# A change to a kernel

A Trainium2 kernel in raw Bass. Each change is traced through the code before it is run; then its result is given, and at the end why.

## The inputs

From the reference program:

~~~python
D_MODEL = 2048
BATCH = 1
SEQ = 512
DEPTH = 1
BLOCK = 128
ROPE_THETA = 10000.0
LN_EPS = 1e-5
A_HEADS = 16
A_KV_HEADS = 2
A_GROUP = A_HEADS // A_KV_HEADS
A_HEAD_DIM = 64
A_WINDOW = 128
A_WIDTH = A_HEADS * A_HEAD_DIM
A_KV_WIDTH = A_KV_HEADS * A_HEAD_DIM
B_PATTERNS = ((128, 1), (512, 4), (2048, 16))
B_N_GROUPS = len(B_PATTERNS)
B_HEADS_PER_GROUP = 4
B_HEAD_DIM = 128
B_GROUP_WIDTH = B_HEADS_PER_GROUP * B_HEAD_DIM
B_QKV_WIDTH = B_N_GROUPS * B_GROUP_WIDTH
B_OUT_WIDTH = B_GROUP_WIDTH
N_BRANCHES = 2
IN_SIZES = (A_WIDTH, A_KV_WIDTH, A_KV_WIDTH, A_WIDTH,
            B_QKV_WIDTH, B_QKV_WIDTH, B_QKV_WIDTH, B_OUT_WIDTH,
            D_MODEL, D_MODEL)
D_IN = sum(IN_SIZES)
IN_OFFSETS = tuple(int(o) for o in np.cumsum(IN_SIZES)[:-1])
DN_ALPHA = float((2 * DEPTH) ** 0.25)
DN_BETA = float((8 * DEPTH) ** -0.25)
kernel_name = "hybrid_swa_sink_dilated_gated_deepnorm"
_drawn_inputs = setup_inputs
def setup_inputs(seed: int = 0) -> dict:
    key = jax.random.key(seed)
    ks = jax.random.split(key, 10)
    x = jax.random.normal(ks[0], (BATCH, SEQ, D_MODEL), jnp.float32)
    positions = jnp.broadcast_to(jnp.arange(SEQ, dtype=jnp.int32)[None, :], (BATCH, SEQ))
    col_scale = np.concatenate([
        np.full((n,), DN_BETA if i in (2, 6) else 1.0, np.float32) for i, n in enumerate(IN_SIZES)])
    w_in = (jax.random.normal(ks[1], (DEPTH, D_MODEL, D_IN), jnp.float32)
            * (D_MODEL ** -0.5) * jnp.asarray(col_scale))
    b_gate = 0.01 * jax.random.normal(ks[2], (DEPTH, N_BRANCHES, D_MODEL), jnp.float32)
    sinks = 0.5 * jax.random.normal(ks[3], (DEPTH, A_HEADS), jnp.float32)
    w_pa = jax.random.normal(ks[4], (DEPTH, A_WIDTH, D_MODEL), jnp.float32) * (A_WIDTH ** -0.5) * DN_BETA
    w_pb = jax.random.normal(ks[5], (DEPTH, B_OUT_WIDTH, D_MODEL), jnp.float32) * (B_OUT_WIDTH ** -0.5) * DN_BETA
    w_out = jax.random.normal(ks[6], (DEPTH, D_MODEL, D_MODEL), jnp.float32) * (D_MODEL ** -0.5) * DN_BETA
    ln_g = 1.0 + 0.02 * jax.random.normal(ks[7], (DEPTH, D_MODEL), jnp.float32)
    ln_b = 0.02 * jax.random.normal(ks[8], (DEPTH, D_MODEL), jnp.float32)
    return {"x": x, "positions": positions, "w_in": w_in, "b_gate": b_gate, "sinks": sinks,
            "w_pa": w_pa, "w_pb": w_pb, "w_out": w_out, "ln_g": ln_g, "ln_b": ln_b}
def setup_inputs(seed=0):
    import zlib
    import numpy as np
    out = dict(_drawn_inputs(seed))
    spreads = {}
    factors = {'w_in': 3.684,
     'b_gate': 27.455,
     'sinks': 37.309,
     'w_pa': 5.534,
     'w_pb': 6.467,
     'w_out': 4.201,
     'ln_g': 7.989,
     'ln_b': 8.087}
    for name, (base, spread) in spreads.items():
        noise = np.random.default_rng([zlib.crc32(name.encode()), seed]).standard_normal(out[name].shape)
        drawn = base * np.exp(spread * noise) if base else spread * noise
        out[name] = __import__('jax').numpy.asarray(drawn.astype(out[name].dtype))
    for name, factor in factors.items():
        out[name] = (out[name] * factor).astype(out[name].dtype)
    return out
~~~

## The kernel

This version passes the check below. Parts that the changes do not touch are left out, as marked.

~~~python
from contextlib import ExitStack
import concourse.bass as bass
from concourse import mybir
F32 = mybir.dt.float32
F32R = mybir.dt.float32r
I32 = mybir.dt.int32
ALU = mybir.AluOpType
ACT = mybir.ActivationFunctionType
P = 128
SEQ = 512
D = 2048
NR = 4
KT = D // P
A_HEADS, A_KV, A_DH = 16, 2, 64
B_GROUPS, B_HEADS, B_DH = 3, 4, 128
A_WIDTH = A_HEADS * A_DH
KV_WIDTH = A_KV * A_DH
GW = B_HEADS * B_DH
QA = 0
KA = QA + A_WIDTH
GA = KA + 2 * KV_WIDTH
QB = GA + A_WIDTH
KB = QB + B_GROUPS * GW
VB = KB + B_GROUPS * GW
GB = VB + B_GROUPS * GW
MG = GB + GW
ALPHA = 2.0 ** 0.25
EPS = 1e-5
A_SCALE = A_DH ** -0.5
B_SCALE = B_DH ** -0.5
MASKED = -1.0e30
RING = 4
LOADS = 4
SLOT = 1024
PRO_JOBS = 12
A_ITERS, A_JOBS, A_UNITS = 4, 8, 8
B_JOBS, B_UNITS = 24, 4
M_ITERS, M_JOBS = 8, 12
O_ITERS, O_JOBS = 4, 8
WARM_UP = 40
AHEAD = 2
def job_a(i): return i * A_JOBS + PRO_JOBS
def job_b(h): return h * B_JOBS + (PRO_JOBS + A_ITERS * A_JOBS)
def job_m(n): return n * M_JOBS + (PRO_JOBS + A_ITERS * A_JOBS + B_HEADS * B_JOBS)
def job_o(n): return n * O_JOBS + (PRO_JOBS + A_ITERS * A_JOBS + B_HEADS * B_JOBS + M_ITERS * M_JOBS)
def fills_a(bank, i): return i
def fills_b(bank, h): return h * (3 if bank < 3 else 2) + fills_a(bank, A_ITERS)
def fills_m(bank, n): return n * 2 + fills_b(bank, B_HEADS)
def fills_o(bank, n): return n + fills_m(bank, M_ITERS)
def ropes_a(i, tile): return i * 2 + (1 + tile)
def ropes_b(h, tile): return h * 6 + (1 + 2 * A_ITERS + tile)
def unit_a(i): return i * A_UNITS
def unit_b(h): return h * B_UNITS + A_ITERS * A_UNITS
def stages(starts, usual, first=None):
    plan = {}
    for k, name in ((0, "normalise"), (2, "values"), (1, "turn_probs"), (3, "scores")):
        for u, start in enumerate(starts):
            late = (first if first and u == 0 else usual) + (0,)
            plan.setdefault(start + late[k], []).append((name, u))
    return plan
A_PLAN = stages([u * 3 for u in range(A_UNITS)], (2, 3, 5), (3, 5, 6))
B_PLAN = stages([1 + u * 5 for u in range(B_UNITS)], (3, 4, 7))
B_PLAN_MERGE = stages([u * 3 for u in range(B_UNITS)], (1, 2, 4))
def groups(spec, together=2):
    job = 0
    for g, (jobs, banks, *tail) in enumerate(spec):
        apart, last_banks = jobs - together, tail[0] if tail else banks
        blocks = [(q, bank, bank == banks[0], bank == banks[-1]) for q in range(apart) for bank in banks]
        blocks += [(q, bank, bank == last_banks[0], bank == last_banks[-1]) for bank in last_banks for q in range(apart, jobs)]
        for n, (q, bank, opens, _) in enumerate(blocks):
            yield job + q, g, q, bank, q == 0, q == jobs - 1, opens, n == 0 or blocks[n - 1][3]
        job += jobs
A_BLOCKS = list(groups([(8, (0, 1, 2, 3))]))
B_BLOCKS = list(groups([(8, (0, 1, 2)), (8, (3, 0, 1, 2), (0, 1, 2, 3)), (8, (0, 1, 2, 3))]))
ROPE_PLAN = {g + 1: (b[1], b[3]) for g, b in enumerate(B_BLOCKS) if b[5] and b[1] < 2 and b[3] < 3}
ROPE_PLAN_FIRST = {g + (2 if b[1] == 0 and b[3] < 2 else 1): (b[1], b[3])
                   for g, b in enumerate(B_BLOCKS) if b[5] and b[1] < 2 and b[3] < 3}
M_BLOCKS = list(groups([(4, (0, 1)), (4, (2, 3)), (2, (0, 1)), (2, (2, 3))], 1))
O_BLOCKS = list(groups([(8, (0, 1, 2, 3))], 1))
O_BLOCKS_LAST = list(groups([(8, (0, 1, 2, 3))], RING))
LN_SPLIT = (1024, 896, 896, 1408)
LN_FIRST = 1024
def build(nc, xT, x, pos, w_in, gate_bias, sinks, w_pa, w_pb, w_out, ln_g, ln_b, rope_rows, mask_a_in, mask_b_in, out):
    with ExitStack() as ctx:
        base = (nc.sbuf_base + 63) // 64 * 64
        fence = ctx.enter_context(nc.sbuf_tensor("arena", [P, (nc.sbuf_usable_end - base - 64) // 4], F32))
        del fence
        top = [base]
        def at(name, offset, shape, dt=F32):
            return nc.alloc_sbuf_tensor_at(name, shape, dt, offset=offset)
        def sb(name, shape, dt=F32):
            n = 4
            for s in shape[1:]:
                n *= s
            where, top[0] = top[0], top[0] + (n + 31) // 32 * 32
            assert top[0] <= nc.sbuf_usable_end
            return at(name, where, shape, dt)
        def sem(name):
            return ctx.enter_context(nc.semaphore(name))
# ... lines 100 to 102 left out
        og_at = top[0]
# ... lines 104 to 107 left out
        q_b, k_b = sb("q_b", [P, B_GROUPS, SEQ]), sb("k_b", [P, B_GROUPS, SEQ])
        branch_at = top[0]
        v_b = sb("v_b", [P, NR, B_GROUPS * B_DH])
        mask_b = sb("mask_b", [P, NR * SEQ + 2 * P])
        probs_b = sb("probs_b", [P, SEQ + 2 * P])
        gate_b = sb("gate_b", [P, SEQ])
        q_a = at("q_a", branch_at, [P, 2, SEQ])
        gate_a = at("gate_a", branch_at + 4096, [P, 2, SEQ])
        v_hi_a, v_lo_a = (at(n, branch_at + where, [P, 4, A_KV, P], F32R)
                          for n, where in (("v_hi_a", 8192), ("v_lo_a", 12288)))
        mask_a = at("mask_a", branch_at + 16384, [P, 2 * P])
        probsT_lo = at("probsT_lo", branch_at + 17408, [P, 4, P], F32R)
        probs_a = at("probs_a", shared_at + 6144, [P, 2, 2, 2 * P + 1])
        q_split = at("q_split", og_at + 8 * 2048, [P, 4, SEQ], F32R)
        k_hi_a, k_lo_a = (at(n, og_at + 4 * 12 * SEQ + 8 * 2048 + where, [P, A_KV, SEQ], F32R)
# ... lines 123 to 139 left out
        rope_col = sb("rope_col", [P, 2])
        gbias = sb("gbias", [P, 2 * KT])
        sink_row = sb("sink_row", [P, A_HEADS])
        sink_scaled, sink_now = sb("sink_scaled", [P, A_HEADS]), sb("sink_now", [P, 4])
        rowmax, negmax = sb("rowmax", [P, 2, 2]), sb("negmax", [P, 2, 2])
        denom, rdenom = sb("denom", [P, 2, 2]), sb("rdenom", [P, 2, 2])
        stats = sb("stats", [P, NR, O_ITERS, 6])
        variance, root, correction = sb("variance", [P, NR]), sb("root", [P, NR]), sb("correction", [P, NR])
        meanvar, rstd, shift = sb("meanvar", [P, NR, 2]), sb("rstd", [P, NR]), sb("shift", [P, NR])
        acc = [ctx.enter_context(nc.psum_tensor(f"acc{b}", [P, SEQ], F32)) for b in range(4)]
        ps_scores = ctx.enter_context(nc.psum_tensor("ps_scores", [P, 2 * SEQ], F32))
        ps_turn = ctx.enter_context(nc.psum_tensor("ps_turn", [P, SEQ], F32))
        ps_out = ctx.enter_context(nc.psum_tensor("ps_out", [P, SEQ], F32))
# ... lines 153 to 159 left out
        ident_step, table_step, table_arg, table_done = sem("ident_step"), sem("table_step"), sem("table_arg"), sem("table_done")
        sink_step, sink_set = sem("sink_step"), sem("sink_set")
        swapped, rope_parts, rope_done = sem("swapped"), sem("rope_parts"), sem("rope_done")
        v_out, v_turned, v_hi_ready, v_a_ready = sem("v_out"), sem("v_turned"), sem("v_hi_ready"), sem("v_a_ready")
        k_split, q_hi_done, q_ready = sem("k_split"), sem("q_hi_done"), sem("q_ready")
        sig_ready, rows_copied = sem("sig_ready"), sem("rows_copied")
        masked_ready = sem("masked_ready")
        scores_ready, rowmax_ready, negmax_ready = sem("scores_ready"), sem("rowmax_ready"), sem("negmax_ready")
        probs_ready, probsT_psum, probsT_ready = sem("probs_ready"), sem("probsT_psum"), sem("probsT_ready")
        probsT_rest, recip_ready, normalised = sem("probsT_rest"), sem("recip_ready"), sem("normalised")
        out_psum, out_gated = sem("out_psum"), sem("out_gated")
# ... lines 171 to 183 left out
        def by_block(t):
            return t.rearrange("p (b r j) -> p r b j", b=4, r=NR)
        def by_residue(t):
            return t.rearrange("p (r b j) -> p r b j", b=4, r=NR)
        def twice(t):
            return t.rearrange("p b v (c d) -> p (b v) c d", c=2)
        def turned_v():
            return ps_turn.rearrange("p (n d) -> p n d", d=A_DH).unsqueeze(2).to_broadcast([P, 8, 2, A_DH])
        def swap_place(first, group, tile):
            if first and group == 0 and tile > 0:
                return q_a[:, tile - 1, :]
            return shifted_odd[:] if (3 * group + tile) % 2 else shifted[:]
# ... lines 196 to 198 left out
            def job(n, first, off, pieces):
                slot = off % RING
                loads = reversed(list(pieces(raw[:, slot, :])))
                if not first:
                    sp.wait_ge(lo_done, n + (off - RING + 1 - PRO_JOBS + 4))
                for dst, src in loads:
                    sp.dma_start(dst, src).then_inc(raw_in[slot], 16)
            def wait_split(n):
                m, part = divmod(n, 3)
                if part == 0:
                    sp.wait_ge(lo_done, m + 1)
                else:
                    sp.wait_ge(x_lo_done, 2 * m + part)
            def halves(dst, src):
                return [(dst[h:h + P // 2], src[h:h + P // 2]) for h in (0, P // 2)]
            def load_a(i, q):
                def pieces(t):
                    for half, col in enumerate((QA, GA)):
                        for k in range(2):
                            c = 512 * half + 256 * k
                            src = w_in_v[:, 2 * q + k, col:col + A_WIDTH].rearrange("p (v c) -> p v c", v=A_KV)
                            yield (t[:, c:c + 256].rearrange("p (v c) -> p v c", v=A_KV), src[:, :, bass.ds(i * P, P)])
                return pieces
# ... lines 222 to 246 left out
            def load_o(n, q):
                return lambda t: [part for k in range(2)
                                  for part in halves(t[:, 512 * k:512 * k + 512], w_out_v[:, 2 * q + k, bass.ds(n * 512, 512)])]
# ... lines 250 to 270 left out
            def iter_a(i, done):
                for q in range(done, A_JOBS):
                    job(job_a(i), False, q, load_a(i, q))
            def iter_b(h, first):
                for k in range(B_JOBS):
                    job(job_b(h), False, k, load_b(h, k // 8, k % 8))
                    if first and k == 15:
                        sp.wait_ge(og_ready, 2 * A_ITERS)
                        sp.dma_start(mask_b[:], mask_b_in).then_inc(mask_b_in_sem, 16)
            def iter_m(n):
                for k in range(M_JOBS):
                    g, q = ((0, k) if k < 4 else (1, k - 4) if k < 8 else (2, k - 8) if k < 10 else (3, k - 10))
                    job(job_m(n), False, k, load_m(n, g, q))
# ... lines 284 to 316 left out
        def _(pool):
            nc.gpsimd.memset(ident[:], 0.0).then_inc(ident_step, 1)
            pool.wait_ge(ident_step, 1)
            nc.gpsimd.affine_select(out=ident[:], in_=ident[:], compare_op=ALU.not_equal, fill=1.0, base=0,
                                    pattern=[[-1, P]], channel_multiplier=1).then_inc(ident_step, 1)
            def low(dst, slot, hi, n):
                pool.wait_ge(hi_done, n + 1)
                left, right = slice(0, SLOT // 2), slice(SLOT // 2, SLOT)
                nc.gpsimd.tensor_tensor(dst[:, left], raw[:, slot, left], hi[:, left].bitcast(F32), ALU.subtract)
                nc.gpsimd.tensor_tensor(dst[:, right], raw[:, slot, right], hi[:, right].bitcast(F32), ALU.subtract)\
                    .then_inc(lo_done, 1)
# ... lines 328 to 333 left out
            for r in range(NR):
                columns = z[:, r, LN_SPLIT[r]:D]
                pool.wait_ge(centred, r + 1)
                nc.gpsimd.tensor_tensor(columns, columns, g_row[:, LN_SPLIT[r]:D], ALU.mult).then_inc(finished, 1)
                pool.wait_ge(finished, 2 * r + 1)
                nc.gpsimd.tensor_tensor(columns, columns, b_row[:, LN_SPLIT[r]:D], ALU.add).then_inc(finished, 1)
        @block.scalar
        def _(act):
            def high(n, off):
                s = off % RING
                act.wait_ge(raw_in[s], n * (16 * LOADS // RING) +
                            (16 * LOADS * (off // RING + 1) - 16 * (LOADS - 1) * PRO_JOBS // RING))
                act.wait_ge(slot_used, n + (off - 2 * RING - RING + 1))
                nc.scalar.activation(w_hi[:, s, :], raw[:, s, :], ACT.Copy).then_inc(hi_done, 1)
            def exps_a(u, a):
                lo, buf = P if u % 4 == 0 else 0, u % 2
                act.wait_ge(negmax_ready, a + 1)
                for hh in range(2):
                    s = probs_a[:, buf, hh, lo:2 * P + 1]
                    e = nc.scalar.activation(s, s, ACT.Exp, bias=negmax[:, buf, hh:hh + 1], scale=A_SCALE,
                                             accum_out=denom[:, buf, hh:hh + 1])
                e.then_inc(probs_ready, 1)
            def exps_b(u, a):
                act.wait_ge(negmax_ready, a + 1)
                nc.scalar.activation(probs_b[:], probs_b[:], ACT.Exp, bias=negmax[:, u % 2, 0:1], scale=B_SCALE,
                                     accum_out=denom[:, u % 2, 0:1]).then_inc(probs_ready, 1)
            def normalise_b(u, a):
                act.wait_ge(recip_ready, a + 1)
                nc.scalar.activation(probs_b[:], probs_b[:], ACT.Copy, scale=rdenom[:, u % 2, 0:1]).then_inc(normalised, 1)
            def probs_out(kind, u, a):
                act.wait_ge(probsT_psum, a + 1)
                if kind == "b" or u:
                    act.wait_ge(out_psum, a)
                c = 2 if kind == "a" and u % 4 == 0 else 0
                dst = (probsT_hi if kind == "a" else probsT)[:, c:4, :]
                src = ps_turn[:, c * P:4 * P].rearrange("p (c q) -> p c q", q=P)
                nc.scalar.activation(dst, src, ACT.Copy).then_inc(probsT_ready, 1)
            def q_high(i):
                act.wait_ge(rope_done, ropes_a(i, 2))
                for hh in range(2):
                    rows = slice(A_DH * hh, A_DH * hh + A_DH)
                    nc.scalar.activation(q_split[rows, 2 + hh, :], q_a[rows, 1, :], ACT.Copy).then_inc(q_hi_done, 1)
            def attend(kind, plan, g, first_unit, i, between=None):
                if kind == "a" and g == 4:
                    q_high(i)
                for stage, u in plan.get(g, ()):
                    if stage == "scores":
                        if between:
                            between()
                        (exps_a if kind == "a" else exps_b)(u, first_unit + u)
                    if stage == "normalise" and kind == "b":
                        normalise_b(u, first_unit + u)
                    if stage == "turn_probs":
                        probs_out(kind, u, first_unit + u)
            for n in range(PRO_JOBS):
                m, part = divmod(n, 3)
                act.wait_ge(raw_in[n % RING], 16 * (n // RING + 1))
                k = 4 * m + 2 * (part - 1)
                dst = w_hi[:, m, :] if part == 0 else x_hi[:, k:k + 2, :].rearrange("p k c -> p (k c)")
                nc.scalar.activation(dst, raw[:, n % RING, :], ACT.Copy).then_inc(hi_done, 1)
            for off in range(AHEAD):
                high(job_a(0), off)
            def swap_halves(dst, src, half, done):
                if not (isinstance(done, int) and done == 0):
                    act.wait_ge(rope_done, done)
                for k in range(P // half):
                    last = nc.scalar.activation(dst[half * k:half * (k + 1), :],
                                                src[half * (k ^ 1):half * ((k ^ 1) + 1), :], ACT.Copy)
                last.then_inc(swapped, 1)
            low_half, high_half = slice(0, P // 2), slice(P // 2, P)
            def sines_a():
                act.wait_ge(table_arg, 2)
                for rows in (low_half, high_half):
                    c = nc.scalar.activation(cos_a[rows, :], rest_cos[low_half, :], ACT.Sin)
                c.then_inc(table_done, 1)
                for rows in (low_half, high_half):
                    c = nc.scalar.activation(sin_a[rows, :], rest_sin[low_half, :], ACT.Sin, scale=rope_col[low_half, 1:2])
                c.then_inc(table_done, 1)
            def sines_b():
                for rows in (low_half, high_half):
                    c = nc.scalar.activation(cos_b[rows, :], rest_cos[high_half, :], ACT.Sin)
                c.then_inc(table_done, 1)
                for rows, sign in ((low_half, -1.0), (high_half, 1.0)):
                    c = nc.scalar.activation(sin_b[rows, :], rest_sin[high_half, :], ACT.Sin, scale=sign)
                c.then_inc(table_done, 1)
            def iter_a(i, with_attention):
                for g, (job, _, _, bank, _, last, opens, _) in enumerate(A_BLOCKS):
                    if with_attention:
                        attend("a", A_PLAN, g, unit_a(i - 1), i - 1)
                    if not with_attention and g == 2:
                        act.wait_ge(kv_full, 2)
                        nc.scalar.activation(by_block(vT_a[:]), by_residue(ps_out[:]), ACT.Copy).then_inc(v_out, 1)
                        swap_halves(shifted[:], ps_scores[:, 0:SEQ], 32, 0)
# ... lines 427 to 441 left out
                            act.wait_ge(og_ready, i * 2 + (bank - 3))
                        nc.scalar.activation(by_block(gate_a[:, bank - 2, :]), by_residue(acc[bank][:]), ACT.Sigmoid)\
                            .then_inc(sig_ready, 1)
                    if opens:
                        high(job_a(i), job + AHEAD)
            def swap_first():
                act.wait_ge(full[0], fills_b(0, 0) + 1)
                swap_halves(shifted[:], acc[0][:], 64, ropes_b(0, 0))
            def iter_b(h, first):
                for g, (job, group, _, bank, _, last, opens, _) in enumerate(B_BLOCKS):
# ... lines 452 to 463 left out
                    if last and group == 1 and bank == 3:
                        act.wait_ge(full[3], fills_b(3, h) + 1)
                        act.wait_ge(og_ready, h + 2 * A_ITERS)
                        nc.scalar.activation(gate_b[:], acc[3][:], ACT.Sigmoid).then_inc(sig_ready, 1)
                    if last and group == 2:
                        act.wait_ge(full[bank], fills_b(bank, h) + (3 if bank < 3 else 2))
# ... lines 470 to 492 left out
            def merged_high(lo, hi, ready):
                act.wait_ge(merged_ready, ready)
                act.wait_ge(full[3], fills_m(3, M_ITERS - 1) + 1)
                nc.scalar.activation(x_hi[:, lo:hi, :], merged[:, lo:hi, :], ACT.Copy).then_inc(merged_hi_ready, 1)
            def iter_o(n, last_iter):
                for g, (job, _, _, bank, _, last, opens, _) in enumerate(O_BLOCKS):
                    if opens and not (last_iter and job + AHEAD >= O_JOBS):
                        high(job_o(n), job + AHEAD)
# ... lines 501 to 532 left out
        def _(dve):
            step = [0]
            def chain(instruction):
                step[0] += 1
                instruction.then_inc(table_step, 1)
                dve.wait_ge(table_step, step[0])
# ... lines 539 to 544 left out
            def reduce_angle(dst, src, unit, offset):
                chain(nc.vector.tensor_scalar(turns[:], src, 1.0 / (two_pi * unit), offset, ALU.mult, ALU.add))
                chain(nc.vector.tensor_scalar(turns[:], turns[:], magic, -magic, ALU.add, ALU.add))
                for k, c in enumerate((c1, c2, c3)):
                    chain(nc.vector.scalar_tensor_tensor(dst, turns[:], -c * unit, src if k == 0 else dst,
                                                         ALU.mult, ALU.add))
            def x_low(e):
                n = 3 * (e // 2) + 1 + e % 2
                dve.wait_ge(hi_done, n + 1)
                lo, hi = (t[:, 2 * e:2 * e + 2, :].rearrange("p k c -> p (k c)") for t in (x_lo, x_hi))
                nc.vector.tensor_tensor(lo, raw[:, n % RING, :], hi.bitcast(F32), ALU.subtract).then_inc(x_lo_done, 1)
            for e in range(8):
                x_low(e)
# ... lines 558 to 561 left out
            for rest, turn in ((rest_cos, 0.25), (rest_sin, 0.0)):
                reduce_angle(rest[:], angle[:], 1.0, turn)
                chain(nc.vector.tensor_scalar(rest[:], rest[:], two_pi * turn, -pi, ALU.add, ALU.max))
                nc.vector.tensor_scalar(rest[:], rest[:], pi, None, ALU.min).then_inc(table_arg, 1)
            dve.wait_ge(small_in, 48)
            nc.vector.tensor_scalar(sink_scaled[:], sink_row[:], 1.0 / A_SCALE, None, ALU.mult).then_inc(sink_step, 1)
            dve.wait_ge(sink_step, 1)
            dve.wait_ge(table_done, 2)
            def rope(dst, swapped_src, src, src_full, src_free, filled, done, branch, cos, sin):
                to_order, from_order = (by_block, by_residue) if branch == "a" else (lambda t: t, lambda t: t)
                dve.wait_ge(src_full, filled)
                dve.wait_ge(swapped, done + 1)
                nc.vector.tensor_tensor(to_order(dst), from_order(src), from_order(cos[:]), ALU.mult).then_inc(rope_parts, 1)
                nc.vector.tensor_tensor(swapped_src, swapped_src, sin[:], ALU.mult).then_inc(src_free, 1)
                dve.wait_ge(rope_parts, done + 1)
                dve.wait_ge(src_free, filled)
                nc.vector.tensor_tensor(to_order(dst), to_order(dst), from_order(swapped_src), ALU.add).then_inc(rope_done, 1)
            def mask_max_a(u, a):
                j, b, buf = *divmod(u, 4), u % 2
                lo = P if b == 0 else 0
                dve.wait_ge(scores_ready, a + 1)
                if u >= 2:
                    dve.wait_ge(probsT_psum, a - 1)
                nc.vector.tensor_copy(probs_a[:, buf, :, 2 * P:2 * P + 1], sink_now[:, 2 * j:2 * j + 2].unsqueeze(2))
                nc.vector.tensor_tensor(probs_a[:, buf, :, lo:2 * P], ps_scores[:].rearrange("p (h k) -> p h k", h=2)[:, :, lo:2 * P],
                                        mask_a[:, lo:2 * P].unsqueeze(1).to_broadcast([P, 2, 2 * P - lo]), ALU.add)\
                    .then_inc(masked_ready, 1)
                dve.wait_ge(masked_ready, a + 1)
                nc.vector.tensor_reduce(rowmax[:, buf, :], probs_a[:, buf, :, lo:2 * P + 1], mybir.AxisListType.X, ALU.max)\
                    .then_inc(rowmax_ready, 1)
                dve.wait_ge(rowmax_ready, a + 1)
                nc.vector.tensor_scalar(negmax[:, buf, :], rowmax[:, buf, :], -A_SCALE, None, ALU.mult)\
                    .then_inc(negmax_ready, 1)
            def mask_max_b(u, a):
                dve.wait_ge(scores_ready, a + 1)
                dve.wait_ge(probsT_psum, a)
                nc.vector.tensor_tensor(probs_b[:, 0:SEQ], ps_scores[:, 0:SEQ], mask_b[:, u * SEQ:(u + 1) * SEQ], ALU.add)
                nc.vector.tensor_tensor(probs_b[:, SEQ:SEQ + 2 * P], ps_scores[:, SEQ:SEQ + 2 * P],
                                        mask_b[:, NR * SEQ:NR * SEQ + 2 * P], ALU.add).then_inc(masked_ready, 1)
                dve.wait_ge(masked_ready, a + 1)
                nc.vector.tensor_reduce(rowmax[:, u % 2, 0:1], probs_b[:], mybir.AxisListType.X, ALU.max)\
                    .then_inc(rowmax_ready, 1)
                dve.wait_ge(rowmax_ready, a + 1)
                nc.vector.tensor_scalar(negmax[:, u % 2, 0:1], rowmax[:, u % 2, 0:1], -B_SCALE, None, ALU.mult)\
                    .then_inc(negmax_ready, 1)
            def normalise(kind, u, a):
                j = u % 2
                dve.wait_ge(probs_ready, a + 1)
                n = 2 if kind == "a" else 1
                nc.vector.reciprocal(rdenom[:, j, 0:n], denom[:, j, 0:n]).then_inc(recip_ready, 1)
                if kind == "b":
                    return
                dve.wait_ge(recip_ready, a + 1)
                for hh in range(n):
                    p = probs_a[:, j, hh, (P if u % 4 == 0 else 0):2 * P]
                    last = nc.vector.tensor_scalar(p, p, rdenom[:, j, hh:hh + 1], None, ALU.mult)
                last.then_inc(normalised, 1)
            def probs_rest(kind, u, a):
                if kind == "a":
                    c = 2 if u % 4 == 0 else 0
                    dve.wait_ge(probsT_ready, a + 1)
                    if u:
                        dve.wait_ge(out_psum, a)
                    nc.vector.tensor_tensor(probsT_lo[:, c:4, :], ps_turn[:, c * P:4 * P].rearrange("p (c q) -> p c q", q=P),
                                            probsT_hi[:, c:4, :].bitcast(F32), ALU.subtract).then_inc(probsT_rest, 1)
                else:
                    dve.wait_ge(probsT_psum, a + 1)
                    dve.wait_ge(out_psum, a)
                    nc.vector.tensor_copy(probsT[:, 4:6, :],
                                          ps_scores[:, SEQ + 2 * P:2 * SEQ].rearrange("p (c q) -> p c q", c=2))\
                        .then_inc(probsT_rest, 1)
            def split_gated(kind, gated, tile, done):
                hi, lo = (t[:, bass.ds(tile, 1), :].rearrange("p t s -> p (t s)") for t in (og_hi, og_lo))
                if kind == "a":
                    hi, lo, gated = by_residue(hi), by_residue(lo), by_block(gated)
                nc.vector.tensor_copy(hi, gated).then_inc(og_hi_ready, 1)
                dve.wait_ge(og_hi_ready, done + 1)
                nc.vector.tensor_tensor(lo, gated, hi.bitcast(F32), ALU.subtract).then_inc(og_ready, 1)
            def gate_out(kind, u, a, i):
                dve.wait_ge(out_psum, a + 1)
                j, b = divmod(u, 4)
                if kind == "a":
                    for hh in range(2):
                        g = gate_a[half[hh], j, b * P:(b + 1) * P]
                        last = nc.vector.tensor_tensor(g, ps_out[half[hh], hh * P:hh * P + P], g, ALU.mult)
                else:
                    g = gate_b[:, u * P:(u + 1) * P]
                    last = nc.vector.tensor_tensor(g, ps_out[:, 0:P], g, ALU.mult)
                last.then_inc(out_gated, 1)
                if kind == "a" and b == 3:
                    dve.wait_ge(out_gated, a + 1)
                    split_gated(kind, gate_a[:, j, :], i + A_ITERS * j, i * 2 + j)
                if kind == "b" and u == 3:
                    dve.wait_ge(out_gated, a + 1)
                    split_gated(kind, gate_b[:], i + 2 * A_ITERS, i + 2 * A_ITERS)
            def attend(kind, plan, g, first_unit, i):
                if kind == "a" and g == 0:
                    nc.vector.tensor_copy(sink_now[:], sink_scaled[:, bass.ds(i * 4, 4)]).then_inc(sink_set, 1)
                    dve.wait_ge(sink_set, i + 1)
                if kind == "b" and g == 0:
                    dve.wait_ge(mask_b_in_sem, 16)
                for stage, u in plan.get(g, ()):
                    a = first_unit + u
                    if stage == "scores":
                        (mask_max_a if kind == "a" else mask_max_b)(u, a)
                    elif stage == "normalise":
                        normalise(kind, u, a)
                    elif stage == "turn_probs":
                        probs_rest(kind, u, a)
                    elif stage == "values":
                        gate_out(kind, u, a, i)
                if kind == "a" and g == 7:
                    split_q(1, i * 2)
            def gate(dst, src, bank, done):
                dve.wait_ge(sig_ready, done + 1)
                nc.vector.tensor_tensor(dst, src, dst, ALU.mult).then_inc(free[bank], 1)
            dve.wait_ge(v_hi_ready, 1)
            nc.vector.tensor_tensor(twice(v_lo_a), turned_v(), twice(v_hi_a).bitcast(F32), ALU.subtract).then_inc(v_a_ready, 1)
# ... lines 680 to 682 left out
            for kv in range(A_KV):
                for hh in range(2):
                    nc.vector.tensor_copy(k_hi_a[half[hh], kv, :], k_rot[half[kv], :]).then_inc(k_split, 1)
            dve.wait_ge(k_split, 4)
            for kv in range(A_KV):
# ... lines 688 to 690 left out
            def split_q(j, done):
                dve.wait_ge(rope_done, done + 2 + j)
                if j == 0:
                    for hh in range(2):
                        nc.vector.tensor_copy(q_split[half[hh], hh, :], q_a[half[hh], 0, :]).then_inc(q_hi_done, 1)
                dve.wait_ge(q_hi_done, done * 2 + (2 * j + 2))
                for hh in range(2):
                    nc.vector.tensor_tensor(q_split[half[1 - hh], 2 * j + hh, :], q_a[half[hh], j, :],
                                            q_split[half[hh], 2 * j + hh, :].bitcast(F32), ALU.subtract).then_inc(q_ready, 1)
            def iter_a(i, with_attention):
                for g, (job, _, _, bank, _, last, opens, _) in enumerate(A_BLOCKS):
                    if with_attention:
                        attend("a", A_PLAN, g, unit_a(i - 1), i - 1)
                    if A_BLOCKS[g - 1][2:4] == (A_JOBS - 1, 0):
                        rope_q(i, 0)
                        if with_attention:
                            dve.wait_ge(scores_ready, unit_a(i) - A_UNITS // 2)
                        split_q(0, i * 2)
                    if A_BLOCKS[g - 1][2:4] == (A_JOBS - 1, 1):
                        if with_attention:
                            dve.wait_ge(scores_ready, unit_a(i))
                        rope_q(i, 1)
                    if last and bank >= 2:
                        gate(by_block(gate_a[:, bank - 2, :]), by_residue(acc[bank][:]), bank, i * 2 + (bank - 2))
            def rope_q(i, j):
                rope(q_a[:, j, :], (shifted, shifted_a)[j][:], acc[j][:], full[j], free[j], fills_a(j, i) + 1, ropes_a(i, j), "a", cos_a, sin_a)
            def iter_b(h, first):
                for g, (job, group, _, bank, _, last, opens, _) in enumerate(B_BLOCKS):
# ... lines 719 to 723 left out
                    if done_group < 2:
                        if not first and done_group == 0 and tile == 0:
                            dve.wait_ge(scores_ready, unit_b(h))
                        rope((q_b, k_b)[done_group][:, tile, :], swap_place(first, done_group, tile), acc[tile][:],
                             full[tile], free[tile], fills_b(tile, h) + (done_group + 1), ropes_b(h, 3 * done_group + tile), "b", cos_b, sin_b)
# ... lines 729 to 754 left out
            def merged_low(lo, hi, ready):
                dve.wait_ge(merged_hi_ready, ready)
                nc.vector.tensor_tensor(x_lo[:, lo:hi, :], merged[:, lo:hi, :], x_hi[:, lo:hi, :].bitcast(F32),
                                        ALU.subtract).then_inc(merged_lo_ready, 1)
# ... lines 759 to 837 left out
            def x_moving(k):
                return x_hi[:, k, :], x_lo[:, k, :]
# ... lines 840 to 849 left out
            def scores_b(u):
                q = slice(u * P, u * P + P)
                nc.tensor.matmul(ps_scores[:, 0:SEQ], q_b[:, 0, q], k_b[:, 0, :], start=True, stop=True)
                nc.tensor.matmul(ps_scores[:, SEQ:SEQ + P], q_b[:, 1, q], k_b[:, 1, q], start=True, stop=True)
                nc.tensor.matmul(ps_scores[:, SEQ + P:SEQ + 2 * P], q_b[:, 2, q], k_b[:, 2, q], start=True, stop=True)\
                    .then_inc(scores_ready, 1)
            def attend(kind, plan, g, first_unit, i):
                for stage, u in plan.get(g, ()):
                    a = first_unit + u
                    if stage == "scores":
                        if kind == "a":
                            if u % 4 == 0:
                                pe.wait_ge(q_ready, i * 4 + (u // 2 + 2))
                            if u:
                                pe.wait_ge(negmax_ready, a)
                            scores_a(u)
                        else:
                            if u == 0:
                                pe.wait_ge(rope_done, ropes_b(i, 6))
                            pe.wait_ge(negmax_ready, a)
                            pe.wait_ge(probsT_rest, a)
                            scores_b(u)
                    elif stage == "turn_probs":
                        pe.wait_ge(normalised, a + 1)
                        if kind == "b" or u:
                            pe.wait_ge(probsT_ready, a)
                            pe.wait_ge(probsT_rest, a)
                        if kind == "a":
                            for hh in range(2):
                                for kb in ((1,) if u % 4 == 0 else (0, 1)):
                                    c = (2 * kb + hh) * P
                                    last = nc.tensor.transpose(ps_turn[:, c:c + P], probs_a[:, u % 2, hh, kb * P:kb * P + P],
                                                               ident[:])
                        else:
                            for c in range(6):
                                dst = ps_turn[:, c * P:c * P + P] if c < 4 else ps_scores[:, (c + 2) * P:(c + 3) * P]
                                last = nc.tensor.transpose(dst, probs_b[:, c * P:c * P + P], ident[:])
                        last.then_inc(probsT_psum, 1)
                    elif stage == "values":
                        pe.wait_ge(probsT_ready, a + 1)
                        pe.wait_ge(probsT_rest, a + 1)
                        if kind == "b" or u:
                            pe.wait_ge(out_gated, a)
                        if kind == "a":
                            j, b = divmod(u, 4)
                            kbs = (1,) if b == 0 else (0, 1)
                            for kb in kbs:
                                for n, (v, p) in enumerate(((v_hi_a, probsT_hi), (v_hi_a, probsT_lo), (v_lo_a, probsT_hi))):
                                    last = nc.tensor.matmul(ps_out[:, 0:2 * P], v[:, b - 1 + kb, j, :],
                                                            p[:, 2 * kb:2 * kb + 2, :].rearrange("p c q -> p (c q)"),
                                                            start=kb == kbs[0] and n == 0, stop=kb == 1 and n == 2)
                        else:
                            if u == 0:
                                for bank in range(4):
                                    pe.wait_ge(free[bank], fills_b(bank, i + 1))
                            for c in range(6):
                                tile, grp = (c, 0) if c < 4 else (u, c - 3)
                                last = nc.tensor.matmul(ps_out[:, 0:P], v_b[:, tile, grp * P:grp * P + P], probsT[:, c, :],
                                                        start=c == 0, stop=c == 5)
                        last.then_inc(out_psum, 1)
# ... lines 910 to 923 left out
            def ready(n, off):
                pe.wait_ge(lo_done, n + (off + 1 - PRO_JOBS + 4))
# ... lines 926 to 1014 left out
def kernel(x, positions, w_in, b_gate, sinks, w_pa, w_pb, w_out, ln_g, ln_b):
# ... lines 1016 to 1019 left out
        np.asarray(a) for a in (x, positions, w_in, b_gate, sinks, w_pa, w_pb, w_out, ln_g, ln_b))
# ... lines 1021 to 1023 left out
                          np.where(p % 64 < 32, -1.0, 1.0)], axis=1).astype(np.float32)
    in_block = (4 * np.arange(32)[None, :] + np.arange(NR)[:, None]).reshape(-1)
    dist = in_block[:, None] - np.concatenate([in_block - P, in_block])[None, :]
    mask_a = np.where((dist >= 0) & (dist < 128), 0.0, MASKED).astype(np.float32)
    far = t.reshape(NR, P)[:, :, None] - t[None, None, :]
    near = np.where((far >= 0) & (far <= 128), 0.0, MASKED).transpose(1, 0, 2).reshape(P, NR * SEQ)
    step = p[:, None] - p[None, :]
    by4 = np.where(step >= 0, 0.0, MASKED)
    by16 = np.where((step >= 0) & (step % 4 == 0), 0.0, MASKED)
    mask_b = np.concatenate([near, by4, by16], axis=1).astype(np.float32)
    arrays = {
        "xT": np.ascontiguousarray(x[0].T[:, t]),
        "x": x[0],
# ... lines 1037 to 1044 left out
    args = [nc.dram_tensor(n, a.shape, mybir.dt.from_np(a.dtype), kind="ExternalInput").ap() for n, a in arrays.items()]
    out = nc.dram_tensor("out", (1, SEQ, D), F32, kind="ExternalOutput").ap()
# ... lines 1047 to 1050 left out
~~~

## The check

Each version is built for the chip and then run in the instruction-level simulator with its race detector on. The run must end, and the outputs must be finite and agree with the reference within bounds. A version can fail by a data race, a semaphore race, a deadlock, NaN or inf, wrong values, a read of memory that it has not written, or a refusal by the build. The simulator fills memory that was never written with NaN and refuses most reads of bytes that still belong to an earlier tile.

## Change 1, to the kernel above

~~~diff
--- before.py
+++ after.py
@@ -73,7 +73,7 @@
 A_BLOCKS = list(groups([(8, (0, 1, 2, 3))]))
 B_BLOCKS = list(groups([(8, (0, 1, 2)), (8, (3, 0, 1, 2), (0, 1, 2, 3)), (8, (0, 1, 2, 3))]))
 ROPE_PLAN = {g + 1: (b[1], b[3]) for g, b in enumerate(B_BLOCKS) if b[5] and b[1] < 2 and b[3] < 3}
-ROPE_PLAN_FIRST = {g + (2 if b[1] == 0 and b[3] < 2 else 1): (b[1], b[3])
+ROPE_PLAN_FIRST = {g + ((4, 3, 2)[b[3]] if b[1] == 0 else 1): (b[1], b[3])
                    for g, b in enumerate(B_BLOCKS) if b[5] and b[1] < 2 and b[3] < 3}
 M_BLOCKS = list(groups([(4, (0, 1)), (4, (2, 3)), (2, (0, 1)), (2, (2, 3))], 1))
 O_BLOCKS = list(groups([(8, (0, 1, 2, 3))], 1))
@@ -108,15 +108,15 @@
         q_b, k_b = sb("q_b", [P, B_GROUPS, SEQ]), sb("k_b", [P, B_GROUPS, SEQ])
         branch_at = top[0]
         v_b = sb("v_b", [P, NR, B_GROUPS * B_DH])
-        mask_b = sb("mask_b", [P, NR * SEQ + 2 * P])
+        mask_b = sb("mask_b", [P, NR, SEQ + 2 * P])
         probs_b = sb("probs_b", [P, SEQ + 2 * P])
-        gate_b = sb("gate_b", [P, SEQ])
+        gate_b = at("gate_b", og_at + 23 * 2048, [P, SEQ])
         q_a = at("q_a", branch_at, [P, 2, SEQ])
         gate_a = at("gate_a", branch_at + 4096, [P, 2, SEQ])
         v_hi_a, v_lo_a = (at(n, branch_at + where, [P, 4, A_KV, P], F32R)
                           for n, where in (("v_hi_a", 8192), ("v_lo_a", 12288)))
-        mask_a = at("mask_a", branch_at + 16384, [P, 2 * P])
-        probsT_lo = at("probsT_lo", branch_at + 17408, [P, 4, P], F32R)
+        mask_a = at("mask_a", branch_at + 16384, [P, 2 * P + 1])
+        probsT_lo = at("probsT_lo", branch_at + 17440, [P, 4, P], F32R)
         probs_a = at("probs_a", shared_at + 6144, [P, 2, 2, 2 * P + 1])
         q_split = at("q_split", og_at + 8 * 2048, [P, 4, SEQ], F32R)
         k_hi_a, k_lo_a = (at(n, og_at + 4 * 12 * SEQ + 8 * 2048 + where, [P, A_KV, SEQ], F32R)
@@ -140,8 +140,8 @@
         rope_col = sb("rope_col", [P, 2])
         gbias = sb("gbias", [P, 2 * KT])
         sink_row = sb("sink_row", [P, A_HEADS])
-        sink_scaled, sink_now = sb("sink_scaled", [P, A_HEADS]), sb("sink_now", [P, 4])
-        rowmax, negmax = sb("rowmax", [P, 2, 2]), sb("negmax", [P, 2, 2])
+        sink_scaled = sb("sink_scaled", [P, A_HEADS])
+        negmax = sb("negmax", [P, 2, 2])
         denom, rdenom = sb("denom", [P, 2, 2]), sb("rdenom", [P, 2, 2])
         stats = sb("stats", [P, NR, O_ITERS, 6])
         variance, root, correction = sb("variance", [P, NR]), sb("root", [P, NR]), sb("correction", [P, NR])
@@ -163,8 +163,7 @@
         v_out, v_turned, v_hi_ready, v_a_ready = sem("v_out"), sem("v_turned"), sem("v_hi_ready"), sem("v_a_ready")
         k_split, q_hi_done, q_ready = sem("k_split"), sem("q_hi_done"), sem("q_ready")
         sig_ready, rows_copied = sem("sig_ready"), sem("rows_copied")
-        masked_ready = sem("masked_ready")
-        scores_ready, rowmax_ready, negmax_ready = sem("scores_ready"), sem("rowmax_ready"), sem("negmax_ready")
+        scores_ready, negmax_ready = sem("scores_ready"), sem("negmax_ready")
         probs_ready, probsT_psum, probsT_ready = sem("probs_ready"), sem("probsT_psum"), sem("probsT_ready")
         probsT_rest, recip_ready, normalised = sem("probsT_rest"), sem("recip_ready"), sem("normalised")
         out_psum, out_gated = sem("out_psum"), sem("out_gated")
@@ -350,12 +349,12 @@
                 act.wait_ge(negmax_ready, a + 1)
                 for hh in range(2):
                     s = probs_a[:, buf, hh, lo:2 * P + 1]
-                    e = nc.scalar.activation(s, s, ACT.Exp, bias=negmax[:, buf, hh:hh + 1], scale=A_SCALE,
+                    e = nc.scalar.activation(s, s, ACT.Exp, bias=negmax[:, buf, hh:hh + 1], scale=-1.0,
                                              accum_out=denom[:, buf, hh:hh + 1])
                 e.then_inc(probs_ready, 1)
             def exps_b(u, a):
                 act.wait_ge(negmax_ready, a + 1)
-                nc.scalar.activation(probs_b[:], probs_b[:], ACT.Exp, bias=negmax[:, u % 2, 0:1], scale=B_SCALE,
+                nc.scalar.activation(probs_b[:], probs_b[:], ACT.Exp, bias=negmax[:, u % 2, 0:1], scale=-1.0,
                                      accum_out=denom[:, u % 2, 0:1]).then_inc(probs_ready, 1)
             def normalise_b(u, a):
                 act.wait_ge(recip_ready, a + 1)
@@ -374,8 +373,6 @@
                     rows = slice(A_DH * hh, A_DH * hh + A_DH)
                     nc.scalar.activation(q_split[rows, 2 + hh, :], q_a[rows, 1, :], ACT.Copy).then_inc(q_hi_done, 1)
             def attend(kind, plan, g, first_unit, i, between=None):
-                if kind == "a" and g == 4:
-                    q_high(i)
                 for stage, u in plan.get(g, ()):
                     if stage == "scores":
                         if between:
@@ -385,6 +382,8 @@
                         normalise_b(u, first_unit + u)
                     if stage == "turn_probs":
                         probs_out(kind, u, first_unit + u)
+                if kind == "a" and g == 9:
+                    q_high(i)
             for n in range(PRO_JOBS):
                 m, part = divmod(n, 3)
                 act.wait_ge(raw_in[n % RING], 16 * (n // RING + 1))
@@ -420,6 +419,8 @@
                 for g, (job, _, _, bank, _, last, opens, _) in enumerate(A_BLOCKS):
                     if with_attention:
                         attend("a", A_PLAN, g, unit_a(i - 1), i - 1)
+                    if with_attention and g == 5:
+                        high(job_a(i), 1 + AHEAD)
                     if not with_attention and g == 2:
                         act.wait_ge(kv_full, 2)
                         nc.scalar.activation(by_block(vT_a[:]), by_residue(ps_out[:]), ACT.Copy).then_inc(v_out, 1)
@@ -442,7 +443,7 @@
                             act.wait_ge(og_ready, i * 2 + (bank - 3))
                         nc.scalar.activation(by_block(gate_a[:, bank - 2, :]), by_residue(acc[bank][:]), ACT.Sigmoid)\
                             .then_inc(sig_ready, 1)
-                    if opens:
+                    if opens and not (with_attention and g == 4):
                         high(job_a(i), job + AHEAD)
             def swap_first():
                 act.wait_ge(full[0], fills_b(0, 0) + 1)
@@ -576,33 +577,23 @@
                 dve.wait_ge(rope_parts, done + 1)
                 dve.wait_ge(src_free, filled)
                 nc.vector.tensor_tensor(to_order(dst), to_order(dst), from_order(swapped_src), ALU.add).then_inc(rope_done, 1)
+            def masked(dst, scores, mask, scale, least):
+                return nc.vector.tensor_tensor_reduce(dst, scores, mask, -scale, -MASKED, ALU.add, ALU.min, least)
             def mask_max_a(u, a):
-                j, b, buf = *divmod(u, 4), u % 2
-                lo = P if b == 0 else 0
+                lo, buf = P if u % 4 == 0 else 0, u % 2
                 dve.wait_ge(scores_ready, a + 1)
                 if u >= 2:
                     dve.wait_ge(probsT_psum, a - 1)
-                nc.vector.tensor_copy(probs_a[:, buf, :, 2 * P:2 * P + 1], sink_now[:, 2 * j:2 * j + 2].unsqueeze(2))
-                nc.vector.tensor_tensor(probs_a[:, buf, :, lo:2 * P], ps_scores[:].rearrange("p (h k) -> p h k", h=2)[:, :, lo:2 * P],
-                                        mask_a[:, lo:2 * P].unsqueeze(1).to_broadcast([P, 2, 2 * P - lo]), ALU.add)\
-                    .then_inc(masked_ready, 1)
-                dve.wait_ge(masked_ready, a + 1)
-                nc.vector.tensor_reduce(rowmax[:, buf, :], probs_a[:, buf, :, lo:2 * P + 1], mybir.AxisListType.X, ALU.max)\
-                    .then_inc(rowmax_ready, 1)
-                dve.wait_ge(rowmax_ready, a + 1)
-                nc.vector.tensor_scalar(negmax[:, buf, :], rowmax[:, buf, :], -A_SCALE, None, ALU.mult)\
-                    .then_inc(negmax_ready, 1)
+                dve.wait_ge(ident_step, 2)
+                for hh in range(2):
+                    last = masked(probs_a[:, buf, hh, lo:2 * P + 1], ps_scores[:, hh * SEQ + lo:hh * SEQ + 2 * P + 1],
+                                  mask_a[:, lo:2 * P + 1], A_SCALE, negmax[:, buf, hh:hh + 1])
+                last.then_inc(negmax_ready, 1)
             def mask_max_b(u, a):
                 dve.wait_ge(scores_ready, a + 1)
                 dve.wait_ge(probsT_psum, a)
-                nc.vector.tensor_tensor(probs_b[:, 0:SEQ], ps_scores[:, 0:SEQ], mask_b[:, u * SEQ:(u + 1) * SEQ], ALU.add)
-                nc.vector.tensor_tensor(probs_b[:, SEQ:SEQ + 2 * P], ps_scores[:, SEQ:SEQ + 2 * P],
-                                        mask_b[:, NR * SEQ:NR * SEQ + 2 * P], ALU.add).then_inc(masked_ready, 1)
-                dve.wait_ge(masked_ready, a + 1)
-                nc.vector.tensor_reduce(rowmax[:, u % 2, 0:1], probs_b[:], mybir.AxisListType.X, ALU.max)\
-                    .then_inc(rowmax_ready, 1)
-                dve.wait_ge(rowmax_ready, a + 1)
-                nc.vector.tensor_scalar(negmax[:, u % 2, 0:1], rowmax[:, u % 2, 0:1], -B_SCALE, None, ALU.mult)\
+                dve.wait_ge(ident_step, 2)
+                masked(probs_b[:], ps_scores[:, 0:SEQ + 2 * P], mask_b[:, u, :], B_SCALE, negmax[:, u % 2, 0:1])\
                     .then_inc(negmax_ready, 1)
             def normalise(kind, u, a):
                 j = u % 2
@@ -648,16 +639,19 @@
                     g = gate_b[:, u * P:(u + 1) * P]
                     last = nc.vector.tensor_tensor(g, ps_out[:, 0:P], g, ALU.mult)
                 last.then_inc(out_gated, 1)
-                if kind == "a" and b == 3:
+                if kind == "a" and b == 3 and j == 1:
                     dve.wait_ge(out_gated, a + 1)
                     split_gated(kind, gate_a[:, j, :], i + A_ITERS * j, i * 2 + j)
                 if kind == "b" and u == 3:
                     dve.wait_ge(out_gated, a + 1)
                     split_gated(kind, gate_b[:], i + 2 * A_ITERS, i + 2 * A_ITERS)
+            def sinks_out(j, i):
+                nc.vector.tensor_copy(ps_scores.rearrange("p (h k) -> p h k", h=2)[:, :, 2 * P:2 * P + 1],
+                                      sink_scaled[:, bass.ds(i * 4 + 2 * j, 2)].unsqueeze(2)).then_inc(sink_set, 1)
+                dve.wait_ge(sink_set, i * 2 + (j + 1))
             def attend(kind, plan, g, first_unit, i):
-                if kind == "a" and g == 0:
-                    nc.vector.tensor_copy(sink_now[:], sink_scaled[:, bass.ds(i * 4, 4)]).then_inc(sink_set, 1)
-                    dve.wait_ge(sink_set, i + 1)
+                if kind == "a" and g in (0, 11):
+                    sinks_out(g // 11, i)
                 if kind == "b" and g == 0:
                     dve.wait_ge(mask_b_in_sem, 16)
                 for stage, u in plan.get(g, ()):
@@ -670,8 +664,10 @@
                         probs_rest(kind, u, a)
                     elif stage == "values":
                         gate_out(kind, u, a, i)
-                if kind == "a" and g == 7:
+                if kind == "a" and g == 10:
                     split_q(1, i * 2)
+                if kind == "a" and g == 15:
+                    split_gated(kind, gate_a[:, 0, :], i, i * 2)
             def gate(dst, src, bank, done):
                 dve.wait_ge(sig_ready, done + 1)
                 nc.vector.tensor_tensor(dst, src, dst, ALU.mult).then_inc(free[bank], 1)
@@ -1024,13 +1020,14 @@
                           np.where(p % 64 < 32, -1.0, 1.0)], axis=1).astype(np.float32)
     in_block = (4 * np.arange(32)[None, :] + np.arange(NR)[:, None]).reshape(-1)
     dist = in_block[:, None] - np.concatenate([in_block - P, in_block])[None, :]
-    mask_a = np.where((dist >= 0) & (dist < 128), 0.0, MASKED).astype(np.float32)
+    mask_a = np.where((dist >= 0) & (dist < 128), 0.0, MASKED)
+    mask_a = np.concatenate([mask_a, np.zeros((P, 1))], axis=1).astype(np.float32)
     far = t.reshape(NR, P)[:, :, None] - t[None, None, :]
-    near = np.where((far >= 0) & (far <= 128), 0.0, MASKED).transpose(1, 0, 2).reshape(P, NR * SEQ)
+    near = np.where((far >= 0) & (far <= 128), 0.0, MASKED)
     step = p[:, None] - p[None, :]
     by4 = np.where(step >= 0, 0.0, MASKED)
     by16 = np.where((step >= 0) & (step % 4 == 0), 0.0, MASKED)
-    mask_b = np.concatenate([near, by4, by16], axis=1).astype(np.float32)
+    mask_b = np.stack([np.concatenate([near[r], by4, by16], axis=1) for r in range(NR)], axis=1).astype(np.float32)
     arrays = {
         "xT": np.ascontiguousarray(x[0].T[:, t]),
         "x": x[0],
~~~

### Trace

1. Hunks in order.
- ROPE_PLAN_FIRST: new keys for group 0 of the first B iteration.
- Buffers: `mask_b` becomes [P, 4, 768], `gate_b` moves to `og_at + 23*2048`, `mask_a` gets 257 columns, `probsT_lo` moves to 17440. `sink_now` and `rowmax` go.
- Semaphores `masked_ready` and `rowmax_ready` go.
- ACT: exps use scale -1.0, `q_high` moves from g 4 to the end of g 9, and one `high` moves from g 4 to g 5.
- DVE: `masked` uses `tensor_tensor_reduce`. `sinks_out` writes PSUM `ps_scores` at g 0 and g 11. `split_q(1)` moves to g 10. The j=0 `split_gated` moves to g 15.
- Host: the masks are reshaped.

2. Plans. A_PLAN gives u=0: scores 0, normalise 3, turn 5, values 6. For u>=1: scores 3u, normalise 3u+2, turn 3u+3, values 3u+5. So u=3 is 9, 11, 12, 14; u=4 is 12, 14, 15, 17; u=7 is 21, 23, 24, 26. Within one g the order is normalise, values, turn_probs, scores.

3. Rope keys. Group 0 has 18 blocks, then bank 0 at 18-19, bank 1 at 20-21, bank 2 at 22-23. The old keys are 21, 23, 24; the new ones are 19+4=23, 21+3=24, 23+2=25. Group 1 closes banks 0..2 at 49, 51, 53, giving keys 50, 52, 54, so none collide. Group 1's blocks 25, 26, 27 refill banks 0, 1, 2. DVE at 23, 24, 25 needs PE attention stages no later than 24, all before those blocks. No cycle shows in the printed lines; the ACT swap lines are left out.

4. Space. `mask_b` grows 9216 to 12288 (+3072), `gate_b` leaves (-2048), and the two small tensors leave (-64): +960 bytes. The whole total cannot be formed. Overlays: `mask_a` ends at 16384+1028=17412, below 17440. `probsT_lo` ends at 19488, now over `mask_b` (6144..18432) and `probs_b` (18432..21504). The `mask_b` load follows `sp.wait_ge(og_ready, 2 * A_ITERS)`, and the eighth split follows the last A values, so the old readers are finished.

5. Does `gate_b` clash in the og area? Each half has 12 tiles of 2048 bytes, so byte 23*2048 is `og_lo` tile 11, where `k_lo_a` would also sit. The sigmoid waits `act.wait_ge(og_ready, h + 2 * A_ITERS)`, 8 at h=0, after the last A scores. Splits at h=0,1,2 write lo tiles 8, 9, 10. At h=3 `lo` is exactly `gate_b`, an elementwise in-place subtraction after the hi copy, closed by `dve.wait_ge(og_hi_ready, done + 1)`.

6. Arithmetic. The product is -scale*(scores+mask), and the minimum starting from 1e30 is -max. Exp(-1.0*p + least) gives exp(s*x - max). The sink column holds sink/A_SCALE with mask 0, giving exp(sink - max). Masked entries reach about 1.25e29 positive, finite, and exp goes to 0. Operands are one PSUM and one SBUF input, legal for VectorE. The B read spans two banks; the Trainium skill's advanced details state that one instruction may read several banks. `near[r]` stacked on axis 1 matches `mask_b[:, u, :]`.

7. `q_high` at g 9 and `split_q(1)` at g 10. ACT g 9 needs negmax of unit 3, made at DVE g 9. DVE g 10 then waits `q_hi_done`, and PE needs `q_ready` i*4+4 only at g 12. `q_a` slot 1 is rewritten at g 28. The moved `high(job_a(i), 3)` at g 5 keeps its order among jobs and feeds job 3 at g 12. No fault.

8. `sinks_out(1)` at g 11 writes columns 256 and 768, one in each `ps_scores` bank. Can PE scores(4) at g 12 overlap? PE first does turn_probs(3) at g 12 with `pe.wait_ge(normalised, a + 1)`. DVE normalise(3) comes in g 11 after `sinks_out` and its `sink_set` wait, so PE is held back. Scores(3) was already awaited in mask 3. Ordered.

9. `sinks_out(0)` at g 0: is scores(0) held back likewise? For u=0 PE has only `pe.wait_ge(q_ready, i * 4 + (u // 2 + 2))`, value i*4+2, which `split_q(0)` gave at g 26 of the iteration before. `if u:` skips negmax. After g 26 DVE still does rope_q(1) at g 28 and gates at 29 and 31, then `sinks_out(0)`. No PE line is changed, and no PE line mentions `sink_set`. PE lines of iter_a are left out, but their waits can only be met by increments DVE makes before this point: everything DVE increments after `sinks_out(0)`, starting with negmax, itself needs scores(0). So no wait puts the sink write first.

10. Could the reverse hold, scores(0) before the sink write? DVE waits `scores_ready` a+1 only in mask_max_a(0), after `sinks_out`. The last wait before it, `sig_ready` for bank 3, leads back to PE's block 31, ahead of scores(0). So neither order exists. PE writes both banks of `ps_scores` while VectorE writes columns 256 and 768 of the same banks and quadrants. The bytes probably differ (scores_a is left out), but the skill's PSUM page counts two engines in one bank and quadrant as a collision even at disjoint columns. This recurs for i=0..3.

11. The j=0 split at g 15. At g 14 DVE does normalise(4), then gate_out(3), which writes `gate_a[:, 0, 384:512]` and increments `out_gated` to first+4. The old `dve.wait_ge(out_gated, a + 1)` now applies only to j=1. Waits from there to the copy: probs_rest(4) on `probsT_ready` and `out_psum` first+4; mask(5) on `scores_ready` first+6, `probsT_psum` first+4 and `ident_step` 2.

12. Do these pass through gate_out(3) indirectly? PE turn(4) waits normalised first+5, made before gate_out(3). PE scores(5) waits negmax first+5, made at g 12. PE values(4), which waits `out_gated` first+4, is at g 17. ACT probs_out(4) waits no DVE result later than these. So the copy reads `gate_a` with no semaphore behind the write. The VectorE page says the per-op drain does not make a same-engine read-after-write safe, though one intervening op removed the stale read in its measurement. Three ops intervene here, so values likely hold, but the ordering is not expressed by any wait.

13. Other removed waits: `masked_ready` and `rowmax_ready` joined steps that are now one instruction. `sink_set` counts i*2+1 and i*2+2, matching two increments per iteration. No fault.

14. Weighing. Arithmetic, overlays and counts hold. Two accesses lack an order: the sink write at g 0 against PE's first scores in the same PSUM banks, on every A attention pass and met first, and the `gate_a` read at g 15. A detector working only by bytes and trusting queue order could let both by. The forecast is a data race, the bank conflict on `ps_scores` or the unwaited `gate_a` read.

Verdict before the run: it fails with a data race (chance of passing: 30 in 100).

### Result

The version failed with a data race.

~~~text
PsumBankConflict: PSUM bank conflict (core 0): DVE WRITE(ps_scores) and the earlier PE WRITE(ps_scores) both use PSUM bank 4, partitions 0-31, and nothing orders them: the earlier instruction is PE instruction #334 and engine DVE is only synchronized with PE instructions through #332.
Prior Instruction I-4084 :  PE Matmult out=[dt.float32@ps_scores_set+128:[[1024, 128], [1, 128]]] in=[dt.float32r@k_lo_a_74_set:[[1024, 128], [1, 128]], dt.float32r@q_split_72_set:[[2048, 128], [1, 128]]] start_tensor_calc=False stop_tensor_calc=True tile_size=(128, 128) tile_position=(0, 0) 
Current Instruction I-2776 : DVE TensorCopy out=[dt.float32@ps_scores_set+256:[[1024, 128], [512, 2]]] in=[dt.float32@sink_scaled_98_set:R[DVE_tmp_2783][[16, 128], [1, 2]]]  update:S[sink_set]++1
~~~

## Trying a fix

Steps 9 and 10 found it: the DVE TensorCopy, `ps_scores`+256, stride 512, is `sinks_out(0)`. PE Matmult #334, +128, bank 4, is scores of unit 0; DVE knows PE through #332. PE needs a `sink_set` wait. Step 12's unwaited `gate_a` read needs `out_gated`.

~~~diff
--- before.py
+++ after.py
@@ -668,4 +668,5 @@
                     split_q(1, i * 2)
                 if kind == "a" and g == 15:
+                    dve.wait_ge(out_gated, first_unit + 4)
                     split_gated(kind, gate_a[:, 0, :], i, i * 2)
             def gate(dst, src, bank, done):
@@ -857,4 +858,5 @@
                             if u % 4 == 0:
                                 pe.wait_ge(q_ready, i * 4 + (u // 2 + 2))
+                                pe.wait_ge(sink_set, i * 2 + (u // 4 + 1))
                             if u:
                                 pe.wait_ge(negmax_ready, a)
~~~

PE now holds units 0 and 4 until the sink writes land: counts 2i+1 and 2i+2. DVE reaches both writes without those scores, so no cycle appears, and later increments follow PE's `scores_ready`. The `out_gated` target, first_unit+4, comes from unit 3 at g 14. No space is added. The remaining risk is a fault hidden so far, likely in the moved buffers or the left-out rope lines of the first B iteration. Chance of passing: 80 in 100.

The patched version passed the check.

The run confirms that waiting on `sink_set` in PE clears the reported conflict; the patched version was not run on a chip. It cures the fault and gives up PE's chance to start unit 0's scores before DVE's last gates and the sink copy. The wait for unit 4 is redundant: step 8's chain already held it. Naming #334 as unit 0's scores rests on the left-out `scores_a`. No run tested the `out_gated` wait alone.

## Why change 1 failed

The bank rule comes from the message and from the skill's PSUM page. Before the change the printed DVE lines of the A units only read `ps_scores`, after `scores_ready`, and put the sinks into `probs_a` in SBUF, so none of them wrote a bank of PE's scores. By that page a chip would be harmed if the two overlap: PSUM_COLLISION, with the VectorE write mostly dropped (write against write at disjoint columns measured on one host). This kernel on a chip: not run.

The trace in hindsight. The forecast was right. Steps 9 and 10 decided it, and they hold. For the named pair the message settles step 10's "bytes probably differ": the columns are disjoint. "This recurs for i=0..3" leans on left-out lines for the last pass, as do the PE side of steps 9 and 10, the ACT swaps in step 3 and the place of `k_lo_a` in step 5. The second fault, in steps 11 and 12, also recounts correctly. The message does not test it, and the patched version adds a wait for it that passed only together with the other hunk.

To carry over. When a change adds an access by another engine to a PSUM bank and quadrant that TensorE also writes, find the waits that put it after TensorE's earlier writes there and before its later ones, and look closely at the opening unit, where an `if u:` guard drops the usual wait; disjoint columns do not replace it.
